# A change to a kernel

A Trainium2 kernel in raw Bass for eight cores. Each change is traced through the code before it is run; then its result is given, and at the end why.

## The inputs

From the reference program:

~~~python
D_MODEL = 1024
BATCH = 4
SEQ = 4096
DEPTH = 1
DEC_BATCH = 16
DEC_SEQ = 16
PAST_LEN = 4096
CHUNK = 64
D_MIX = D_MODEL
D_POOL = D_MIX // 2
D_CONV = D_MIX - D_POOL
POOL_WINDOWS = (2, 4, 8, 16)
N_POOL_GROUPS = len(POOL_WINDOWS)
POOL_GROUP = D_POOL // N_POOL_GROUPS
POOL_HIST = max(POOL_WINDOWS) - 1
CONV_WIDTH = 31
CONV_HIST = CONV_WIDTH - 1
D_IN = 2 * D_POOL + 3 * D_CONV
RMS_EPS = 1e-6
LN_EPS = 1e-5
kernel_name = "hymba_pool_conformer_stream"
def setup_inputs(seed: int = 0) -> dict:
    key = jax.random.key(seed)
    ks = jax.random.split(key, 16)
    f32 = jnp.float32
    nrm = lambda k, s: jax.random.normal(k, s, f32)
    return {
        'x_prompt': nrm(ks[0], (BATCH, SEQ, D_MODEL)),
        'x_sample': nrm(ks[1], (DEC_BATCH, DEC_SEQ, D_MODEL)),
        'cache_pool': nrm(ks[2], (DEPTH, DEC_BATCH, POOL_HIST, D_POOL)),
        'cache_conv': 0.5 * nrm(ks[3], (DEPTH, DEC_BATCH, CONV_HIST, D_CONV)),
        'norm_g': 1.0 + 0.05 * nrm(ks[4], (DEPTH, D_MODEL)),
        'w_in': nrm(ks[5], (DEPTH, D_MODEL, D_IN)) * D_MODEL ** -0.5,
        'pool_mix': nrm(ks[6], (DEPTH, N_POOL_GROUPS, POOL_GROUP, POOL_GROUP)) * POOL_GROUP ** -0.5,
        'pool_scale': 1.0 + 0.1 * nrm(ks[7], (DEPTH, D_POOL)),
        'dw_w': nrm(ks[8], (DEPTH, CONV_WIDTH, D_CONV)) * CONV_WIDTH ** -0.5,
        'dw_b': 0.02 * nrm(ks[9], (DEPTH, D_CONV)),
        'ln_g': 1.0 + 0.05 * nrm(ks[10], (DEPTH, D_CONV)),
        'ln_b': 0.02 * nrm(ks[11], (DEPTH, D_CONV)),
        'pw_w': nrm(ks[12], (DEPTH, D_CONV, D_CONV)) * D_CONV ** -0.5,
        'pw_b': 0.02 * nrm(ks[13], (DEPTH, D_CONV)),
        'w_out': nrm(ks[14], (DEPTH, D_MIX, D_MODEL)) * D_MIX ** -0.5,
        'final_g': 1.0 + 0.05 * nrm(ks[15], (D_MODEL,)),
    }
~~~

## The kernel

This version passes the check below. Parts that the changes do not touch are left out, as marked.

~~~python
import functools
from contextlib import ExitStack
import numpy as np
import concourse.bass as bass
import concourse.mybir as mybir
from concourse.bass_utils import run_bass_kernel_spmd
F32 = mybir.dt.float32
BF16 = mybir.dt.bfloat16
ALU = mybir.AluOpType
AF = mybir.ActivationFunctionType
class Sched:
    def __init__(self, nc):
        self.nc = nc
        self.ops = []
        self.last_w = {}
        self.readers = {}
        self.last_dma = {}
        self.cur_batch = {}
        self.batch_last = {}
        self.over = []
    def op(self, eng, fn, reads=(), writes=(), dma=None, batch=None):
        idx = len(self.ops)
        deps = set()
        for k in reads:
            if k in self.last_w:
                deps.add(self.last_w[k])
        for k in writes:
            if k in self.last_w:
                deps.add(self.last_w[k])
            deps.update(self.readers.get(k, ()))
            if k not in self.last_w:
                for new, olds in self.over:
                    if k.startswith(new):
                        for old in olds:
                            if old in self.last_w:
                                deps.add(self.last_w[old])
                            deps.update(self.readers.get(old, ()))
        same_batch = (batch is not None and self.cur_batch.get(dma) == batch)
        if dma is not None and dma in self.last_dma and not same_batch:
            deps.add(self.last_dma[dma])
        deps.discard(idx)
        self.ops.append(dict(eng=eng, fn=fn, deps=deps, dma=dma, batch=batch))
        if batch is not None:
            self.cur_batch[dma] = batch
            self.batch_last[(dma, batch)] = idx
        if dma is not None:
            self.last_dma[dma] = idx
        for k in writes:
            self.last_w[k] = idx
            self.readers[k] = set()
        for k in reads:
            self.readers.setdefault(k, set()).add(idx)
        return idx
    def emit(self, stack):
# ... lines 55 to 98 left out
        for st in cnt:
            nm = ('d_' + st[1]) if isinstance(st, tuple) else ('e_' + st)
            sems[st] = stack.enter_context(nc.semaphore(nm))
# ... lines 102 to 120 left out
NPH = 16
NQ = 4
TAU = 128
VT = 130
UT = 129
WINS = (2, 4, 8, 16)
NTAP = 31
NG = 64
GCH = 8
NCHUNK = 8
EPS_RMS = 1e-6
EPS_LN = 1e-5
NPP = 145
NHG = 4
NXA = 8
def build_program():
    nc = bass.Bass("TRN2", target_bir_lowering=False)
    def din(name, shape):
        return nc.dram_tensor(name, list(shape), F32, kind="ExternalInput").ap()
    def dout(name, shape):
        return nc.dram_tensor(name, list(shape), F32, kind="ExternalOutput").ap()
# ... lines 142 to 146 left out
    wout_d = din("w_out", (128, 8, 1024))
    pww_d = din("pw_w", (128, 4, 512))
# ... lines 149 to 153 left out
    pp_d = din("pp", (128, NPP))
    id_d = din("ident", (128, 128))
# ... lines 156 to 161 left out
    vd_d = nc.dram_tensor("vdram", [NQ, 512, 4 * VT], BF16, kind="Internal").ap()
    base = (nc.sbuf_base + 63) // 64 * 64
    top = nc.sbuf_usable_end
    with ExitStack() as st:
        def at(off, name, shape, dt):
            n = 1
            for s_ in shape[1:]:
                n *= s_
            n *= 2 if dt == BF16 else 4
            off = (off + 31) // 32 * 32
            assert base + off + n <= top, (name, base + off + n, top)
            return nc.alloc_sbuf_tensor_at(name, list(shape), dt, offset=base + off), off + n
        o = 0
        HT, o = at(o, "HT", (128, NQ, 8, 512), BF16)
        z_win = o
        WIN, o = at(o, "WIN", (128, 20, 1024), BF16)
        WOUT, z = at(z_win, "WOUT", (128, 8, 1024), BF16)
        PWW, z = at(z, "PWW", (128, 4, 512), BF16)
# ... lines 180 to 183 left out
        STG = {}
# ... lines 185 to 190 left out
        MIXC = [None, None]
# ... lines 192 to 195 left out
        U, o = at(o, "U", (128, 4, NPH, UT), F32)
# ... lines 197 to 199 left out
        XA = []
# ... lines 201 to 203 left out
        HG = []
# ... lines 205 to 217 left out
        SGC = [None, None]
# ... lines 219 to 222 left out
        VST = [None, None]
        VST[0], o = at(o, "VST0", (128, 4, 4, VT), BF16)
        VST[1], o = at(o, "VST1", (128, 4, 4, VT), BF16)
        TH = [None, None]
        TH[0], o = at(o, "TH0", (128, 512), F32)
        TH[1], o = at(o, "TH1", (128, 512), F32)
        SGP = [None] * 4
# ... lines 230 to 237 left out
        LT = [None, None, None]
# ... lines 239 to 243 left out
        WT = [None, None, None]
        for k in range(3):
            WT[k], o = at(o, "WT%d" % k, (128, 24, 128), BF16)
        WTAB = [None, None]
# ... lines 248 to 253 left out
        XR = [None] * 4
# ... lines 255 to 258 left out
        o = max(o, z)
        GB, o = at(o, "GB", (128, 1024), F32)
        LNG, z = at(o - 4096, "LNG", (128, 512), F32)
        LNB, z = at(z, "LNB", (128, 512), F32)
        STA, o = at(o, "STA", (64, 512), F32)
        STB, o = at(o, "STB", (64, 512), F32)
        FGB, z = at(z_win + 24576, "FGB", (128, 1024), F32)
        ID32, o = at(o, "ID32", (128, 128), F32)
        IDB, o = at(o, "IDB", (128, 128), BF16)
        PP, o = at(o, "PP", (128, NPP), F32)
        o = (o + 31) // 32 * 32
        NEGH, o = at(o, "NEGH", (128, 4), F32)
# ... lines 271 to 274 left out
        o = (o + 31) // 32 * 32
        IOT, o = at(o, "IOT", (128, 16), F32)
        CNT, o = at(o, "CNT", (128, 16), F32)
        INV, o = at(o, "INV", (128, 4, 16), F32)
# ... lines 279 to 295 left out
        PSB_ = [st.enter_context(nc.psum_tensor("PS%d" % s, [128, 512], F32)) for s in range(8)]
        PSH = [p.bitcast(BF16)[:] for p in PSB_]
        S = Sched(nc)
        k_win = ['WIN%d' % m for m in range(12)]
        k_u = ['U%dq%d' % (c, q) for c in range(4) for q in range(4)] + ['U%dh' % c for c in range(4)]
        k_a = ['XA%d' % k for k in range(NXA)] + ['HG%d' % k for k in range(NHG)] + ['PSA', 'PSB', 'PRS'] + \
            ['THH%d' % c for c in range(4)] + ['SGPH%d' % c for c in range(4)]
# ... lines 303 to 305 left out
        k_v1 = ['VST1c%d' % c for c in range(4)] + ['VST1h']
        k_h0 = ['HT%d' % p for p in range(4)]
        for p in range(8, 16):
            S.over.append(('HT%d' % p, ['STG%d' % m for m in (8, 9, 10, 11)]))
        for m in (12, 16):
            S.over.append(('WIN%d' % m, ['STG%d' % i for i in (0, 4, 1, 5)]))
        for q in range(4):
            S.over.append(('VS%d' % q, ['STG%d' % i for i in (2, 6, 3, 7)]))
        for new, olds in (
                ('WOUT', k_win), ('PWW', k_win), ('DWB', k_win),
                ('MIXC', ['VS%d' % q for q in range(4)]), ('CO', k_u),
                ('PL', k_a), ('PA', k_a), ('PB', k_a), ('SGC', ['PA', 'PB']),
# ... lines 318 to 320 left out
                ('WT', ['XA%d' % k for k in range(4, NXA)]),
                ('LNG', ['GB']), ('LNB', ['GB']), ('FGB', ['WIN12']),
                ('JUNKB', k_h0),
                ('MIXCH', k_h0), ('THLNO', k_h0), ('T16', [])):
# ... lines 325 to 327 left out
        def psum():
            while cnt['ps'] % 8 in held:
                cnt['ps'] += 1
            i = cnt['ps'] % 8
            cnt['ps'] += 1
            return i, 'PS%d' % i
        def r3(ap, a):
            return ap.rearrange("p (a b) -> p a b", a=a)
        def load(dst, src, key, chan, eng='sp', extra=()):
            S.op(eng, lambda e: e.dma_start(out=dst, in_=src), writes=[key] + list(extra), dma=chan)
        def act(out, in_, func, reads, writes, **kw):
            S.op('act', lambda e: e.activation(out=out, in_=in_, func=func, **kw), reads=reads, writes=writes)
        def tt(out, a, b, op, reads, writes, eng='dve'):
            S.op(eng, lambda e: e.tensor_tensor(out=out, in0=a, in1=b, op=op), reads=reads, writes=writes)
        def ts(out, a, s1, op0, reads, writes, s2=None, op1=None, eng='dve'):
            if op1 is None:
                S.op(eng, lambda e: e.tensor_scalar(out=out, in0=a, scalar1=s1, scalar2=None, op0=op0),
                     reads=reads, writes=writes)
            else:
                S.op(eng, lambda e: e.tensor_scalar(out=out, in0=a, scalar1=s1, scalar2=s2, op0=op0, op1=op1),
                     reads=reads, writes=writes)
        def stt(out, a, s, b, op0, op1, reads, writes):
            S.op('dve', lambda e: e.scalar_tensor_tensor(out=out, in0=a, scalar=s, in1=b, op0=op0, op1=op1),
                 reads=reads, writes=writes)
        def mm(out, lhsT, rhs, start, stop, reads, writes):
            S.op('pe', lambda e: e.matmul(out, lhsT=lhsT, rhs=rhs, start=start, stop=stop),
                 reads=reads, writes=writes)
        def tr(out, in_, ident, reads, writes):
            S.op('pe', lambda e: e.transpose(out=out, in_=in_, identity=ident), reads=reads, writes=writes)
        MU, MVB, MVA, MGP, MGC = 8, 0, 4, 12, 16
        wkey = {}
        def load_win(lo, hi, chan):
            for m in range(lo, hi):
                wkey[m] = 'WIN%d' % lo
            S.op('pool', lambda e: e.dma_start(out=WIN[:, lo:hi, :],
                                               in_=win_d[:, lo:hi].rearrange("p m k c -> p m (k c)")),
                 writes=['WIN%d' % lo], dma=chan)
        def stage_win(m, eng):
            load(STG[m][:], win_d[:, m].rearrange("p k c -> p (k c)"), 'STG%d' % m, 'w%d' % m, eng)
        def cast_win(m, eng):
            wkey[m] = 'WIN%d' % m
            S.op(eng, lambda e: e.tensor_copy(out=WIN[:, m, :], in_=STG[m][:]), reads=['STG%d' % m],
                 writes=['WIN%d' % m])
        def wk(m, k):
            return WIN[:, m, k * 128:(k + 1) * 128]
        xt_d = xp_d.rearrange("(t p) d -> p t d", p=NPH)
        def load_x(p, eng='sp'):
            s = p % NXA
            load(XA[s][:], xt_d[p], 'XA%d' % s, 'xa%d' % s, eng)
        def gain():
            S.op('dve', lambda e: e.memset(ONE[:], 1.0), writes=['ONE'])
            for hf in range(2):
                b, bk = psum()
                mm(PSB_[b][:], ONE[:], XH[0:1, hf * 512:(hf + 1) * 512], True, True, ['ONE', 'GROW'], [bk])
                act(GB[:, hf * 512:(hf + 1) * 512], PSB_[b][:], AF.Copy, [bk], ['GB'])
        hg_of = {}
        def stat(i, kind):
            c = i * 4 + kind
            return STAT[:, c:c + 1], 'ST%d' % c
        def rms(i, xt, xk, a, npart, junk, junkk):
            ss, ssk = stat(i, a)
            rs, rsk = stat(i, a + 1)
            S.op('act', lambda e: e.activation(out=junk, in_=xt, func=AF.Square, scale=1.0 / 32.0,
                                               accum_out=ss[0:npart, :]),
                 reads=[xk, 'STAT'], writes=[ssk, junkk])
            ts(ss[0:npart, :], ss[0:npart, :], EPS_RMS, ALU.add, [ssk], [ssk])
            tt(rs[0:npart, :], ss[0:npart, :], NEGH[0:npart, 0:1], ALU.pow, [ssk, 'NEGH', 'STAT'], [rsk], eng='pool')
            return rs, rsk
        def pre(p):
            n = 64 if p == 'h' else 128
            i = 16 if p == 'h' else p
            xt = XH[0:64, :] if p == 'h' else XA[p % NXA][:]
            xk = 'XH' if p == 'h' else 'XA%d' % (p % NXA)
            h = cnt['hg'] % NHG
            cnt['hg'] += 1
            rs, rsk = rms(i, xt, xk, 0, n, HG[h][0:n, :], 'HG%d' % h)
            hg_of[p] = h
            stt(HG[h][0:n, :], xt, rs[0:n, :], GB[0:n, :], ALU.mult, ALU.mult, [xk, rsk, 'GB'], ['HG%d' % h])
        def trans(p):
            n = 64 if p == 'h' else 128
            h = hg_of[p]
            b, bk = psum()
            for k in range(8):
                tr(PSH[b][:, k * n:(k + 1) * n], HG[h][0:n, k * 128:(k + 1) * 128], IDB[0:n, 0:n],
                   ['HG%d' % h, 'IDB'], [bk])
            if p == 'h':
                act(HTH[:], r3(PSH[b][:, 0:512], 8), AF.Copy, [bk], ['HTH'])
            else:
                q, pq = p // 4, p % 4
                act(HT[:, q, :, pq * 128:(pq + 1) * 128], r3(PSH[b], 8), AF.Copy, [bk], ['HT%d' % p])
        def proj(q, m):
            b, bk = psum()
            if q == 'h':
                n = 64 if m < 12 else 32
                for k in range(8):
                    mm(PSB_[b][:, 0:n], wk(m, k), HTH[:, k, 0:n], k == 0, k == 7, [wkey[m], 'HTH'], [bk])
            else:
                hk = ['HT%d' % (4 * q + j) for j in range(4)]
                for k in range(8):
                    mm(PSB_[b][:], wk(m, k), HT[:, q, k, :], k == 0, k == 7, [wkey[m]] + hk, [bk])
            return PSB_[b], bk
        def u_unit(q, c):
            acc, bk = proj(q, MU + c)
            if q == 'h':
                act(US[:, c, :, 16:32], r3(acc[:, 0:32], 2), AF.Copy, [bk], ['USn%d' % c])
                act(U[:, c, :, 0:1], acc[:, 32:64].rearrange("p (a b) -> p a b", b=2)[:, :, 1:2], AF.Copy,
                    [bk], ['U%dh' % c])
            else:
                act(U[:, c, 4 * q:4 * q + 4, 1:UT], r3(acc[:], 4), AF.Copy, [bk], ['U%dq%d' % (c, q)])
        def u_first():
            bs = [psum() for _ in range(4)]
            held.update(b for b, _ in bs)
            def tile(j):
                for c in range(4):
                    for k in range(8):
                        mm(PSB_[bs[c][0]][:, j * 128:(j + 1) * 128], wk(MU + c, k),
                           HT[:, 0, k, j * 128:(j + 1) * 128], k == 0, k == 7, [wkey[MU + c], 'HT%d' % j], [bs[c][1]])
            def out():
                for c in range(4):
                    act(U[:, c, 0:4, 1:UT], r3(PSB_[bs[c][0]][:], 4), AF.Copy, [bs[c][1]], ['U%dq0' % c])
                    held.discard(bs[c][0])
            return tile, out
        def v_unit(q, c):
            acc, bk = proj(q, MVB + c)
            if q == 'h':
                act(THH[:, c, :], acc[:, 0:64], AF.Tanh, [bk], ['THH%d' % c], scale=0.5)
                acc2, bk2 = proj(q, MVA + c)
                stt(VS32[:, c, :, 32:48], r3(THH[:, c, 0:32], 2), 1.0, r3(acc2[:, 0:32], 2), ALU.add, ALU.mult,
                    [bk2, 'THH%d' % c], ['VSn%d' % c])
                stt(VH[:, c, :, :], THH[:, c, 32:64].rearrange("p (a b) -> p a b", b=2), 1.0,
                    acc2[:, 32:64].rearrange("p (a b) -> p a b", b=2), ALU.add, ALU.mult,
                    [bk2, 'THH%d' % c], ['VH%d' % c])
                return
            t = cnt['th'] % 2
            cnt['th'] += 1
            act(TH[t][:], acc[:], AF.Tanh, [bk], ['TH%d' % t], scale=0.5)
            acc2, bk2 = proj(q, MVA + c)
            s = q % 2
            th3, ac3 = r3(TH[t][:], 4), r3(acc2[:], 4)
            stt(VST[s][:, c, :, 2:VT], th3, 1.0, ac3, ALU.add, ALU.mult, [bk2, 'TH%d' % t], ['VST%dc%d' % (s, c)])
            v32 = V32T[:, c, :].rearrange("p (t a) -> p a t", t=2)[:, 4 * q:4 * q + 4, :]
            stt(v32, th3[:, :, 126:128], 1.0, ac3[:, :, 126:128], ALU.add, ALU.mult,
                [bk2, 'TH%d' % t], ['V32T%d_%d' % (q, c)])
        def v_halo(q):
            s = q % 2
            S.op('pool', lambda e: e.tensor_copy(out=VST[s][:, :, :, 0:2], in_=VH[:, :, 4 * q:4 * q + 4, :]),
                 reads=['VH%d' % c for c in range(4)], writes=['VST%dh' % s])
        def v_shuffle(q):
            s = q % 2
            S.op('sp', lambda e: e.dma_start(
                out=vd_d[q].rearrange("(c p) x -> p c x", p=128), in_=VST[s][:].rearrange("p c a x -> p c (a x)")),
                reads=['VST%dc%d' % (s, c) for c in range(4)] + ['VST%dh' % s], writes=['VD%d' % q], dma='vw%d' % s)
            S.op('sp', lambda e: e.dma_start(
                out=VS[32 * q:32 * q + 32, :, :],
                in_=vd_d[q].rearrange("(g j) (a x) -> (j a) g x", j=8, a=4)),
                reads=['VD%d' % q], writes=['VS%d' % q], dma='vr%d' % s)
        def add(out, a, b, rd, wr):
            tt(out, a, b, ALU.add, rd, wr)
        def pool_init():
            for t, k in ((PA, 'PA'), (PB, 'PB')):
                S.op('dve', lambda e, t=t: e.memset(t[:, :, 0:1], 0.0), writes=[k])
        def pool_group(c):
            uk = ['U%dq%d' % (c, q) for q in range(4)] + ['U%dh' % c]
            u3 = U[:, c]
            bufs = [(PA[:], 'PA'), (PB[:], 'PB')]
# ... lines 493 to 495 left out
            def level(dst, dk, src, sk, k):
                add(dst[:, k:16, :], src[:, k:16, :], src[:, 0:16 - k, :], sk, [dk])
                add(dst[:, 0:k, 1:UT], src[:, 0:k, 1:UT], src[:, 16 - k:16, 0:TAU], sk, [dk])
            def last(src, sk):
                stt(PL[:, c, :, :], src[:, :, 1:UT], 1.0 / WINS[c], u3[:, :, 1:UT], ALU.mult, ALU.subtract,
                    sk + uk, ['PL%d' % c])
                tt(T16[:], src[:, :, 1:2].rearrange("p a b -> p (a b)"), INV[:, c, :], ALU.mult,
                   sk + ['INV%d' % c], ['T16'])
                tt(PL[:, c, :, 0:1].rearrange("p a b -> p (a b)"), T16[:],
                   u3[:, :, 1:2].rearrange("p a b -> p (a b)"), ALU.subtract, ['T16'] + uk, ['PL%d' % c])
# ... lines 506 to 514 left out
        def pool_sample():
            for m, w in enumerate(WINS):
                uk = ['USn%d' % m, 'USh%d' % m]
                us = US[:, m]
                src, sk = us, uk
                bufs = [(PSA, 'PSA'), (PSB, 'PSB')]
                k = 1
                n = 0
                lo = 16 - (w - 1)
                while k < w:
                    dst, dk = bufs[n % 2]
                    n += 1
                    lo += k
                    add(dst[:, :, lo:32], src[:, :, lo:32], src[:, :, lo - k:32 - k], sk, [dk])
                    src, sk = dst, [dk]
                    k *= 2
                assert lo == 16
                stt(r3(PLS[:, m, :], 2), src[:, :, 16:32], 1.0 / w, us[:, :, 16:32], ALU.mult, ALU.subtract,
                    sk + uk, ['PLS%d' % m])
        def gp_unit(q, c):
            acc, bk = proj(q, MGP + c)
            b, pk = psum()
            if q == 'h':
                act(SGPH[:, c, :], acc[:, 0:32], AF.Silu, [bk], ['SGPH%d' % c])
                mm(PSB_[b][:, 0:32], PMW[:, c, :], PLS[:, c, :], True, True, ['PMW', 'PLS%d' % c], [pk])
                stt(MIXPH[:, c, :], PSB_[b][:, 0:32], PP[:, c:c + 1], SGPH[:, c, :], ALU.mult, ALU.mult,
                    [pk, 'PP', 'SGPH%d' % c], ['MIXPH%d' % c])
                return
            s = cnt['sgp'] % 4
            cnt['sgp'] += 1
            act(SGP[s][:], acc[:], AF.Silu, [bk], ['SGP%d' % s])
            plq = PL[:, c, 4 * q:4 * q + 4, :].rearrange("p a b -> p (a b)")
            mm(PSB_[b][:], PMW[:, c, :], plq, True, True, ['PMW', 'PL%d' % c], [pk])
            stt(plq, PSB_[b][:], PP[:, c:c + 1], SGP[s][:], ALU.mult, ALU.mult,
                [pk, 'PP', 'SGP%d' % s], ['MIXP%d_%d' % (q, c)])
        def load_wt(ch):
            S.op('pool', lambda e: e.dma_start(out=WTAB[ch % 2][:].rearrange("p a b -> p (a b)"), in_=wt_d[:, ch, :]),
                 writes=['WTAB%d' % (ch % 2)], dma='wtab%d' % (ch % 2))
        def build_wt(ch):
            s = ch % 3
            for j in range(8):
                act(WT[s][:, :, j * 16:(j + 1) * 16], WTAB[ch % 2][:], AF.Copy, ['PP', 'WTAB%d' % (ch % 2)],
                    ['WT%d_%d' % (s, j)], scale=PP[:, 13 + j:14 + j])
            if ch + 2 < NCHUNK:
                load_wt(ch + 2)
        vsk = ['VS%d' % q for q in range(4)]
        def conv_chunk(ch):
            s = ch % 3
            for hf in range(2):
                b, bk = psum()
                for gl in range(4):
                    g = ch * 8 + hf * 4 + gl
                    for bb in range(3):
                        mm(PSB_[b][:, gl * 128:(gl + 1) * 128], VS[:, g, 2 - bb:2 - bb + 128],
                           WT[s][:, (hf * 4 + gl) * 3 + bb, :], bb == 0, bb == 2,
                           vsk + ['WT%d_%d' % (s, j) for j in range(8)], [bk])
                c0 = (ch * 8 + hf * 4) * 8
                tt(CO[:, :, c0:c0 + 32], PSB_[b][:].rearrange("p (c t) -> p t c", t=16),
                   DWB[:, c0:c0 + 32].unsqueeze(1).to_broadcast([128, 16, 32]),
                   ALU.add, [bk, 'DWB'], ['CO%d_%d' % (ch, hf)])
        cok = ['CO%d_%d' % (ch, hf) for ch in range(8) for hf in range(2)]
        def conv_sample(cs):
            for c in cs:
                dw = PP[:, 21 + 31 * c:21 + 31 * c + 31]
                for s in range(2):
                    row = VS32[:, c, s, 2:33]
                    win = bass.AP(row.tensor, row.offset, [list(row.ap[0]), [1, 16], [1, NTAP]])
                    tt(PRODS[:, s], win, dw.unsqueeze(1).to_broadcast([128, 16, NTAP]), ALU.mult,
                       ['VSn%d' % c, 'VSh%d' % c, 'PP'], ['PRS'])
                S.op('dve', lambda e, c=c: e.tensor_reduce(
                    out=COS[:, c, :], in_=PRODS[:].rearrange("p s t k -> p (s t) k"),
                    axis=mybir.AxisListType.X, op=ALU.add),
                    reads=['PRS'], writes=['CS%d' % c])
                ts(COS[:, c, :], COS[:, c, :], 0.5, ALU.mult, ['CS%d' % c, 'PP'], ['CS%d' % c],
                   s2=PP[:, 4 + c:5 + c], op1=ALU.add)
        def ln_stats(q):
            for p in range(4 * q, 4 * q + 4):
                S.op('dve', lambda e, p=p: e.bn_stats(out=BNS[:, p, :], in_=CO[:, p, :]),
                     reads=cok, writes=['BNS%d' % p])
            for p in range(4 * q, 4 * q + 4):
                S.op('dve', lambda e, p=p: e.bn_aggr(out=MV[:, p, :], in_=BNS[:, p, :]),
                     reads=['BNS%d' % p], writes=['MV%d' % q])
            ln_rs(MV[:, 4 * q:4 * q + 4, 1:2].rearrange("p a b -> p (a b)"), RLN[:, 4 * q:4 * q + 4], 'MV%d' % q,
                  'RLN%d' % q, 128, 4)
        def ln_rs(var, rs, mk, rk, n, w):
            ts(rs, var, EPS_LN, ALU.add, [mk], [rk])
            tt(rs, rs, NEGH[0:n, 0:w], ALU.pow, [rk, 'NEGH'], [rk], eng='pool')
        def ln_apply_p(q, pq):
            p = 4 * q + pq
            ln_tile(CO[:, p, :], MV[:, p, 0:1], RLN[:, p:p + 1], 128, LNO[:, pq, :], 'LNO%d' % pq,
                    cok + ['MV%d' % q], 'RLN%d' % q)
        def ln_apply(q):
            for pq in range(4):
                ln_apply_p(q, pq)
        def ln_h():
            b, bk = psum()
            for c in range(4):
                tr(PSB_[b][0:32, c * 128:(c + 1) * 128], COS[:, c, :], ID32[:], ['CS%d' % c, 'ID32'], [bk])
            S.op('dve', lambda e: e.bn_stats(out=BNS[0:32, 16, :], in_=PSB_[b][0:32, :]), reads=[bk], writes=['BNS16'])
            S.op('dve', lambda e: e.bn_aggr(out=MV[0:32, 16, :], in_=BNS[0:32, 16, :]), reads=['BNS16'],
                 writes=['MVh'])
            ln_rs(MV[0:32, 16, 1:2], RLN[0:32, 16:17], 'MVh', 'RLNh', 32, 1)
            ln_tile(PSB_[b][0:32, :], MV[0:32, 16, 0:1], RLN[0:32, 16:17], 32, LNOH[:], 'LNOH', [bk, 'MVh'], 'RLNh')
        def lno_trans_h():
            b, bk = psum()
            for c in range(4):
                tr(PSH[b][:, c * 32:(c + 1) * 32], LNOH[:, c * 128:(c + 1) * 128], IDB[0:32, 0:32],
                   ['LNOH', 'IDB'], [bk])
            act(LNOTH[:].rearrange("p a b -> p (a b)"), PSH[b][:, 0:128], AF.Copy, [bk], ['THLNO'])
        def ln_tile(src, mean, rs, n, dst, dk, rd, rk):
            t = cnt['lt'] % 3
            cnt['lt'] += 1
            lt, lk = LT[t][0:n, :], 'LT%d' % t
            stt(lt, src, mean, LNG[0:n, :], ALU.subtract, ALU.mult, rd + ['LNG'], [lk])
            stt(lt, lt, rs, LNB[0:n, :], ALU.mult, ALU.add, [lk, rk, 'LNB'], [lk])
            act(dst, lt, AF.Silu, [lk], [dk])
        def lno_trans(q):
            for cc in range(2):
                b, bk = psum()
                for c in range(2):
                    for pq in range(4):
                        tr(PSH[b][:, c * 512 + pq * 128:c * 512 + pq * 128 + 128],
                           LNO[:, pq, (cc * 2 + c) * 128:(cc * 2 + c + 1) * 128], IDB[:],
                           ['LNO%d' % pq, 'IDB'], [bk])
                act(LNOT[:, cc * 2:cc * 2 + 2, :].rearrange("p a b -> p (a b)"), PSH[b], AF.Copy, [bk],
                    ['LNOT%d' % cc])
        def pw(q):
            s = q if q == 'h' else q % 2
            n = 32 if q == 'h' else 512
            src = LNOTH if q == 'h' else LNOT
            for m in range(4):
                b, bk = psum()
                for c in range(4):
                    mm(PSB_[b][:, 0:n], PWW[:, c, m * 128:(m + 1) * 128], src[:, c, 0:n], c == 0, c == 3,
                       ['PWW', 'THLNO' if q == 'h' else 'LNOT%d' % (c // 2)], [bk])
                dst = MIXCH[:, m, :] if q == 'h' else MIXC[s][:, m, :]
                sg = SGCH[:, m, :] if q == 'h' else SGC[s][:, m, :]
                stt(dst, PSB_[b][:, 0:n], PP[:, 8 + m:9 + m], sg, ALU.add, ALU.mult,
                    [bk, 'PP', ('SGCH_%d' % m if q == 'h' else 'SGC%s_%d' % (s, m))], [('MIXCH_%d' % m if q == 'h' else 'MIXC%s_%d' % (s, m))] )
        def gc_unit(q, m):
            acc, bk = proj(q, MGC + m)
            if q == 'h':
                act(SGCH[:, m, :], acc[:, 0:32], AF.Silu, [bk], ['SGCH_%d' % m])
            else:
                act(SGC[q % 2][:, m, :], acc[:], AF.Silu, [bk], ['SGC%d_%d' % (q % 2, m)])
        def load_xr(p):
            s = p % 4
            load(XR[s][:], xt_d[p], 'XR%d' % s, 'xr%d' % s, 'sp')
        def out_mm(p, nh):
            b, bk = psum()
            n = 32 if p == 'h' else 128
            for e_ in range(8):
                if p == 'h':
                    lh = MIXPH[:, e_, :] if e_ < 4 else MIXCH[:, e_ - 4, :]
                    lk = 'MIXPH%d' % e_ if e_ < 4 else 'MIXCH_%d' % (e_ - 4)
                else:
                    q, pq = p // 4, p % 4
                    if e_ < 4:
                        lh, lk = PL[:, e_, p, :], 'MIXP%d_%d' % (q, e_)
                    else:
                        lh, lk = MIXC[q % 2][:, e_ - 4, pq * 128:(pq + 1) * 128], 'MIXC%d_%d' % (q % 2, e_ - 4)
                mm(PSB_[b][0:n, :], lh, WOUT[:, e_, nh * 512:(nh + 1) * 512], e_ == 0, e_ == 7, [lk, 'WOUT'], [bk])
            xr, xk = (XH[0:32, :], 'XH') if p == 'h' else (XR[p % 4][:], 'XR%d' % (p % 4))
            tt(xr[:, nh * 512:(nh + 1) * 512], PSB_[b][0:n, :], xr[:, nh * 512:(nh + 1) * 512], ALU.add,
               [bk, xk], [xk])
        def fin(p):
            n = 32 if p == 'h' else 128
            i = 16 if p == 'h' else p
            xr, xk = (XH[0:32, :], 'XH') if p == 'h' else (XR[p % 4][:], 'XR%d' % (p % 4))
            return rms(i, xr, xk, 2, n, JUNKB[0:n, :], 'JUNKB')
        def fin2(p, rs, rsk):
            n = 32 if p == 'h' else 128
            xr, xk = (XH[0:32, :], 'XH') if p == 'h' else (XR[p % 4][:], 'XR%d' % (p % 4))
            stt(xr, xr, rs[0:n, :], FGB[0:n, :], ALU.mult, ALU.mult, [xk, rsk, 'FGB'], [xk])
            if p == 'h':
                S.op('sp', lambda e: e.dma_start(out=ys_d, in_=xr), reads=[xk], writes=['o_ys'], dma='st_s')
            else:
                S.op('sp', lambda e: e.dma_start(
                    out=yp_d.rearrange("(t p) d -> p t d", p=NPH)[p], in_=xr),
                    reads=[xk], writes=['o_yp%d' % p], dma='st%d' % (p % 4))
        def state_rows(src, nrows, scale, dst, stg, stgk, reads, okey, chan):
            b, bk = psum()
            for c in range(4):
                tr(PSB_[b][0:nrows, c * 128:(c + 1) * 128], src(c), ID32[:], reads(c) + ['ID32'], [bk])
            act(stg[0:nrows, :], PSB_[b][0:nrows, :], AF.Copy, [bk], [stgk], scale=scale)
            S.op('sp', lambda e: e.dma_start(out=dst, in_=stg[0:nrows, :]), reads=[stgk], writes=[okey], dma=chan)
        def state_out(kind):
            if kind == 'ss_pool':
                for s in range(2):
                    state_rows(lambda c, s=s: US[:, c, s, 17:32], 15, 1.0, ss_pool_d[s * 15:(s + 1) * 15, :],
                               (STA, STB)[s], ('STA', 'STB')[s], lambda c: ['USn%d' % c], 'o_ssp%d' % s,
                               ('st_a', 'st_b')[s])
            elif kind == 'ss_conv':
                for s in range(2):
                    state_rows(lambda c, s=s: VS32[:, c, s, 18:48], 30, 0.5, ss_conv_d[s * 30:(s + 1) * 30, :],
                               (STA, STB)[s], ('STA', 'STB')[s], lambda c: ['VSn%d' % c, 'VSh%d' % c],
                               'o_ssc%d' % s, ('st_a', 'st_b')[s])
            elif kind == 'sp_pool':
                state_rows(lambda c: U[:, c, 1:16, TAU:UT].rearrange("p a b -> p (a b)"), 15, 1.0, sp_pool_d,
                           STA, 'STA', lambda c: ['U%dq%d' % (c, q) for q in range(4)], 'o_spp', 'st_a')
            else:
                state_rows(lambda c: V32T[:, c, 2:32], 30, 0.5, sp_conv_d, STB, 'STB',
                           lambda c: ['V32T%d_%d' % (q, c) for q in range(4)], 'o_spc', 'st_b')
        def cache_prep():
            for m in range(4):
                b, bk = psum()
                tr(PSB_[b][:, 0:30], STA[0:30, m * 128:(m + 1) * 128], ID32[0:30, 0:30], ['STA', 'ID32'], [bk])
                act(US[:, m, :, 1:16], r3(PSB_[b][:, 0:30], 2), AF.Copy, [bk], ['USh%d' % m])
            for c in range(4):
                b, bk = psum()
                tr(PSB_[b][:, 0:60], STB[0:60, c * 128:(c + 1) * 128], ID32[0:60, 0:60], ['STB', 'ID32'], [bk])
                act(VS32[:, c, :, 2:32], r3(PSB_[b][:, 0:60], 2), AF.Copy, [bk],
                    ['VSh%d' % c], scale=2.0)
        JUNKB = at(0, "JUNKB", (128, 1024), BF16)[0]
        S.op('pool', lambda e: e.memset(NEGH[:], -0.5), writes=['NEGH'])
        S.op('pool', lambda e: e.memset(STAT[:], 0.0), writes=['STAT'])
        load(ID32[:], id_d, 'ID32', 'c_id')
        load(XH[0:1, :], ng_d, 'GROW', 'c_gb', 'act')
        load_x(0)
        stage_win(8, 'act')
        stage_win(9, 'sp')
        stage_win(10, 'act')
        load_x(1)
        stage_win(11, 'sp')
        load_x(2)
        load_x(3)
        stage_win(0, 'sp')
        stage_win(4, 'sp')
        load_x(4)
        load_x(5)
        stage_win(1, 'sp')
        stage_win(5, 'sp')
        load_x(6)
        load_x(7)
        stage_win(2, 'sp')
        stage_win(6, 'sp')
        S.op('sp', lambda e: e.dma_start(out=PP[:], in_=pp_d), writes=['PP'], dma='c_pp')
        S.op('dve', lambda e: e.tensor_copy(out=IDB[:], in_=ID32[:]), reads=['ID32'], writes=['IDB'])
        gain()
        load(XH[:], xh_d, 'XH', 'c_xh', 'sp', ['GROW'])
        stage_win(3, 'sp')
        stage_win(7, 'sp')
        load(STA[0:30, :], cpool_d, 'STA', 'c_sta')
        load(STB[0:60, :], cconv_d, 'STB', 'c_stb')
        S.op('pool', lambda e: e.iota(IOT[:], [[1, 16]], base=0, channel_multiplier=0,
                                      allow_small_or_imprecise_dtypes=True), writes=['IOT'])
        utile, uout = u_first()
        pre(0)
        pre(1)
        cast_win(8, 'dve')
        cast_win(9, 'dve')
        trans(0)
        pre(2)
        cast_win(10, 'dve')
        cast_win(11, 'dve')
        trans(1)
        utile(0)
        pre(3)
        cast_win(0, 'pool')
        cast_win(4, 'pool')
        trans(2)
        utile(1)
        for p in range(8, 12):
            load_x(p)
        pre(4)
        cast_win(1, 'pool')
        cast_win(5, 'pool')
        trans(3)
        utile(2)
        pre(5)
        utile(3)
        uout()
        trans(4)
        v_unit(0, 0)
        pre(6)
        cast_win(2, 'pool')
        cast_win(6, 'pool')
        trans(5)
        v_unit(0, 1)
        pre(7)
        cast_win(3, 'pool')
        cast_win(7, 'pool')
        for p in range(12, 16):
            load_x(p)
        trans(6)
        v_unit(0, 2)
        pre('h')
        trans(7)
        v_unit(0, 3)
        pre(8)
        trans('h')
        u_unit(1, 0)
        for c in range(4):
            u_unit('h', c)
        for c in range(4):
            v_unit('h', c)
        v_halo(0)
        v_shuffle(0)
        S.op('pool', lambda e: e.dma_start(out=PMW[:], in_=pmw_d), writes=['PMW'], dma='wpm')
        load_win(12, 16, 'wgp')
        load_win(16, 20, 'wgc')
        pre(9)
        trans(8)
        u_unit(1, 1)
        pre(10)
        trans(9)
        u_unit(1, 2)
        pre(11)
        trans(10)
        u_unit(1, 3)
        pre(12)
        trans(11)
        cache_prep()
        pre(13)
        u_unit(2, 0)
        trans(12)
        pre(14)
        u_unit(2, 1)
        trans(13)
        pre(15)
        u_unit(2, 2)
        trans(14)
        u_unit(2, 3)
        v_halo(1)
        v_unit(1, 0)
        trans(15)
        v_unit(1, 1)
        pool_sample()
        ts(CNT[:], IOT[:], PP[:, 12:13], ALU.add, ['IOT', 'PP'], ['CNT'], s2=1.0, op1=ALU.add)
        for m, w in enumerate(WINS):
            ts(INV[:, m, :], CNT[:], float(w), ALU.min, ['CNT'], ['INV%d' % m])
            S.op('dve', lambda e, m=m: e.reciprocal(out=INV[:, m, :], in_=INV[:, m, :]),
                 reads=['INV%d' % m], writes=['INV%d' % m])
        for c in (3, 2, 1, 0):
            u_unit(3, c)
            conv_sample((c,))
        state_out('ss_pool')
        for c in range(4):
            gp_unit('h', c)
        for c in range(4):
            gc_unit('h', c)
        load_wt(0)
        load_wt(1)
        pool_init()
        pg = iter([x for c in (3, 2, 1, 0) for x in pool_group(c)])
        def pooling(n):
            for _ in range(n):
                f = next(pg, None)
                if f is not None:
                    f()
        v_unit(1, 2)
        pooling(1)
        v_unit(1, 3)
        v_shuffle(1)
        pooling(1)
        load(LNG[:], rows_d[0:1, :].partition_broadcast(128), 'LNG', 'c_gb')
        load(LNB[:], rows_d[1:2, :].partition_broadcast(128), 'LNB', 'c_pp')
        state_out('ss_conv')
        v_halo(2)
        for c in range(4):
            v_unit(2, c)
            if c in (0, 2):
                build_wt(c // 2)
            pooling(1)
        v_shuffle(2)
        v_halo(3)
        for c in range(4):
            v_unit(3, c)
            if c == 0:
                build_wt(2)
            pooling(1)
        v_shuffle(3)
        S.op('pool', lambda e: e.dma_start(out=PWW[:], in_=pww_d), writes=['PWW'], dma='wpm')
        S.op('pool', lambda e: e.dma_start(out=WOUT[:], in_=wout_d), writes=['WOUT'], dma='wgp')
        load(DWB[:], rows_d[2:3, :].partition_broadcast(128), 'DWB', 'c_sta')
        for q in range(4):
            gp_unit(q, 3)
            pooling(1)
        state_out('sp_pool')
        for q in range(4):
            gp_unit(q, 2)
            pooling(1)
        pooling(20)
        ch = 0
        for c in (1, 0):
            for q in range(4):
                conv_chunk(ch)
                if ch + 3 < NCHUNK:
                    build_wt(ch + 3)
                ch += 1
                gp_unit(q, c)
        load(FGB[:], fg_d.partition_broadcast(128), 'FGB', 'c_stb')
        for p in range(4):
            load_xr(p)
        ln_stats(0)
        for m in range(4):
            gc_unit(0, m)
        ln_apply(0)
        ln_h()
        state_out('sp_conv')
        ln_stats(1)
        for m in range(4):
            gc_unit(1, m)
        lno_trans(0)
        pw(0)
        lno_trans_h()
        pw('h')
        ln_apply_p(1, 0)
        ln_apply_p(1, 1)
        pend = None
        def fin_pend():
            fin2(*pend)
            if pend[0] != 'h' and pend[0] + 4 < NPH:
                load_xr(pend[0] + 4)
        for q in range(4):
            for pq in range(4):
                p = 4 * q + pq
                out_mm(p, 0)
                if pend is not None:
                    fin_pend()
                out_mm(p, 1)
                pend = (p,) + fin(p)
                if q < 2:
                    gc_unit(q + 2, pq)
                if pq == 2 and q < 3:
                    lno_trans(q + 1)
                if q < 3 and pq < 2:
                    ln_apply_p(q + 1, pq + 2)
                if q < 2 and pq == 1:
                    ln_stats(q + 2)
                if q < 2 and pq >= 2:
                    ln_apply_p(q + 2, pq - 2)
            if q == 1:
                out_mm('h', 0)
                fin_pend()
                out_mm('h', 1)
                pend = ('h',) + fin('h')
            if q < 3:
                pw(q + 1)
        fin_pend()
        outs = ['o_ys', 'o_ssp0', 'o_ssp1', 'o_ssc0', 'o_ssc1', 'o_spp', 'o_spc']
        outs += ['o_yp%d' % p for p in range(NPH)]
        S.op('sp', None, reads=outs)
        info = S.emit(st)
        info['sbuf'] = base + o_end
        info['top'] = top
    return nc, info
_CACHE = {}
def _get_program():
    if 'nc' not in _CACHE:
        _CACHE['nc'], _CACHE['info'] = build_program()
    return _CACHE['nc']
def _pack_pp(inp, pos0):
    pp = np.zeros((128, NPP), np.float32)
    def col4(v):
        return np.ascontiguousarray(np.asarray(v, np.float32).reshape(4, 128).T)
    pp[:, 0:4] = col4(inp['pool_scale'][0])
    pp[:, 4:8] = col4(inp['dw_b'][0])
    pp[:, 8:12] = col4(inp['pw_b'][0])
    pp[:, 12] = pos0
    r = np.arange(128)
    pp[r, 13 + (r % 32) // 4] = 0.5
    dw = np.asarray(inp['dw_w'][0], np.float32)
# ... lines 978 to 1046 left out
~~~

## The check

Each version is built for the chip and then run in the instruction-level simulator with its race detector on. The run must end, and the outputs must be finite and agree with the reference within bounds. A version can fail by a data race, a semaphore race, a deadlock, NaN or inf, wrong values, a read of memory that it has not written, or a refusal by the build. The simulator fills memory that was never written with NaN and refuses most reads of bytes that still belong to an earlier tile. The race detector takes semaphore waits and drains, with what follows from them, as order. Queue order serves between TensorE's matmuls and transposes, except in the row-tile case below; on another engine it does not order a compute instruction's write after an earlier compute instruction's read, whatever the distance. It also counts as data races, when nothing orders them, two engines on one PSUM bank and 32-partition quadrant, reads included; two matmuls from different row tiles of one tiling mode into one bank and quadrant; and two Pool instructions in which different Q7 cores both read or both write the same 16 partitions, the cores being counted from each operand's start partition. A wait on an engine's compute instruction covers its earlier compute instructions. Most reads of SBUF or PSUM bytes last written under another tensor's name are refused, padding included.

## Change 1, to the kernel above

~~~diff
--- before.py
+++ after.py
@@ -379,7 +379,8 @@
             for hf in range(2):
                 b, bk = psum()
                 mm(PSB_[b][:], ONE[:], XH[0:1, hf * 512:(hf + 1) * 512], True, True, ['ONE', 'GROW'], [bk])
-                act(GB[:, hf * 512:(hf + 1) * 512], PSB_[b][:], AF.Copy, [bk], ['GB'])
+                S.op('dve', lambda e, b=b, hf=hf: e.tensor_copy(out=GB[:, hf * 512:(hf + 1) * 512], in_=PSB_[b][:]),
+                     reads=[bk], writes=['GB'])
         hg_of = {}
         def stat(i, kind):
             c = i * 4 + kind
@@ -434,17 +435,19 @@
                     [bk], ['U%dh' % c])
             else:
                 act(U[:, c, 4 * q:4 * q + 4, 1:UT], r3(acc[:], 4), AF.Copy, [bk], ['U%dq%d' % (c, q)])
-        def u_first():
+        def u_tiles(q):
             bs = [psum() for _ in range(4)]
             held.update(b for b, _ in bs)
-            def tile(j):
-                for c in range(4):
+            def tile(j, cs=(0, 1, 2, 3)):
+                for c in cs:
                     for k in range(8):
                         mm(PSB_[bs[c][0]][:, j * 128:(j + 1) * 128], wk(MU + c, k),
-                           HT[:, 0, k, j * 128:(j + 1) * 128], k == 0, k == 7, [wkey[MU + c], 'HT%d' % j], [bs[c][1]])
+                           HT[:, q, k, j * 128:(j + 1) * 128], k == 0, k == 7, [wkey[MU + c], 'HT%d' % (4 * q + j)],
+                           [bs[c][1]])
             def out():
                 for c in range(4):
-                    act(U[:, c, 0:4, 1:UT], r3(PSB_[bs[c][0]][:], 4), AF.Copy, [bs[c][1]], ['U%dq0' % c])
+                    act(U[:, c, 4 * q:4 * q + 4, 1:UT], r3(PSB_[bs[c][0]][:], 4), AF.Copy, [bs[c][1]],
+                        ['U%dq%d' % (c, q)])
                     held.discard(bs[c][0])
             return tile, out
         def v_unit(q, c):
@@ -728,113 +731,100 @@
         JUNKB = at(0, "JUNKB", (128, 1024), BF16)[0]
         S.op('pool', lambda e: e.memset(NEGH[:], -0.5), writes=['NEGH'])
         S.op('pool', lambda e: e.memset(STAT[:], 0.0), writes=['STAT'])
-        load(ID32[:], id_d, 'ID32', 'c_id')
+        S.op('pool', lambda e: e.iota(IOT[:], [[1, 16]], base=0, channel_multiplier=0,
+                                      allow_small_or_imprecise_dtypes=True), writes=['IOT'])
         load(XH[0:1, :], ng_d, 'GROW', 'c_gb', 'act')
+        load(ID32[:], id_d, 'ID32', 'c_id', 'act')
         load_x(0)
-        stage_win(8, 'act')
+        stage_win(8, 'sp')
         stage_win(9, 'sp')
-        stage_win(10, 'act')
         load_x(1)
+        stage_win(10, 'sp')
         stage_win(11, 'sp')
         load_x(2)
         load_x(3)
-        stage_win(0, 'sp')
-        stage_win(4, 'sp')
-        load_x(4)
-        load_x(5)
-        stage_win(1, 'sp')
-        stage_win(5, 'sp')
-        load_x(6)
-        load_x(7)
-        stage_win(2, 'sp')
-        stage_win(6, 'sp')
-        S.op('sp', lambda e: e.dma_start(out=PP[:], in_=pp_d), writes=['PP'], dma='c_pp')
+        for m in (0, 4, 1, 5, 2, 6, 3, 7):
+            stage_win(m, 'sp')
         S.op('dve', lambda e: e.tensor_copy(out=IDB[:], in_=ID32[:]), reads=['ID32'], writes=['IDB'])
         gain()
         load(XH[:], xh_d, 'XH', 'c_xh', 'sp', ['GROW'])
-        stage_win(3, 'sp')
-        stage_win(7, 'sp')
+        for p in range(4, 8):
+            load_x(p)
+        S.op('sp', lambda e: e.dma_start(out=PP[:], in_=pp_d), writes=['PP'], dma='c_pp')
         load(STA[0:30, :], cpool_d, 'STA', 'c_sta')
         load(STB[0:60, :], cconv_d, 'STB', 'c_stb')
-        S.op('pool', lambda e: e.iota(IOT[:], [[1, 16]], base=0, channel_multiplier=0,
-                                      allow_small_or_imprecise_dtypes=True), writes=['IOT'])
-        utile, uout = u_first()
+        utile, uout = u_tiles(0)
         pre(0)
-        pre(1)
         cast_win(8, 'dve')
         cast_win(9, 'dve')
+        pre(1)
         trans(0)
-        pre(2)
+        utile(0, (0, 1))
         cast_win(10, 'dve')
         cast_win(11, 'dve')
+        pre(2)
         trans(1)
-        utile(0)
+        utile(0, (2, 3))
         pre(3)
-        cast_win(0, 'pool')
-        cast_win(4, 'pool')
         trans(2)
         utile(1)
+        trans(3)
+        utile(2)
+        utile(3)
+        uout()
         for p in range(8, 12):
             load_x(p)
+        for m in (0, 4, 1, 5, 2, 6, 3, 7):
+            cast_win(m, 'pool')
+        for c in range(4):
+            v_unit(0, c)
+        pre('h')
         pre(4)
-        cast_win(1, 'pool')
-        cast_win(5, 'pool')
-        trans(3)
-        utile(2)
+        trans('h')
         pre(5)
-        utile(3)
-        uout()
-        trans(4)
-        v_unit(0, 0)
-        pre(6)
-        cast_win(2, 'pool')
-        cast_win(6, 'pool')
-        trans(5)
-        v_unit(0, 1)
-        pre(7)
-        cast_win(3, 'pool')
-        cast_win(7, 'pool')
-        for p in range(12, 16):
-            load_x(p)
-        trans(6)
-        v_unit(0, 2)
-        pre('h')
-        trans(7)
-        v_unit(0, 3)
-        pre(8)
-        trans('h')
-        u_unit(1, 0)
-        for c in range(4):
-            u_unit('h', c)
         for c in range(4):
             v_unit('h', c)
         v_halo(0)
         v_shuffle(0)
+        utile, uout = u_tiles(1)
+        trans(4)
+        pre(6)
+        trans(5)
+        utile(0)
+        pre(7)
+        trans(6)
+        utile(1)
+        for p in range(12, 16):
+            load_x(p)
+        pre(8)
+        trans(7)
+        utile(2)
+        pre(9)
+        utile(3)
+        uout()
         S.op('pool', lambda e: e.dma_start(out=PMW[:], in_=pmw_d), writes=['PMW'], dma='wpm')
         load_win(12, 16, 'wgp')
         load_win(16, 20, 'wgc')
-        pre(9)
         trans(8)
-        u_unit(1, 1)
+        for c in range(4):
+            u_unit('h', c)
         pre(10)
         trans(9)
-        u_unit(1, 2)
         pre(11)
         trans(10)
-        u_unit(1, 3)
+        cache_prep()
         pre(12)
         trans(11)
-        cache_prep()
+        u_unit(2, 0)
         pre(13)
-        u_unit(2, 0)
+        u_unit(2, 1)
         trans(12)
         pre(14)
-        u_unit(2, 1)
+        u_unit(2, 2)
         trans(13)
         pre(15)
-        u_unit(2, 2)
+        u_unit(2, 3)
         trans(14)
-        u_unit(2, 3)
         v_halo(1)
         v_unit(1, 0)
         trans(15)
@@ -847,12 +837,10 @@
                  reads=['INV%d' % m], writes=['INV%d' % m])
         for c in (3, 2, 1, 0):
             u_unit(3, c)
-            conv_sample((c,))
+            gp_unit('h', c)
+            gc_unit('h', c)
+        conv_sample((0, 1))
         state_out('ss_pool')
-        for c in range(4):
-            gp_unit('h', c)
-        for c in range(4):
-            gc_unit('h', c)
         load_wt(0)
         load_wt(1)
         pool_init()
@@ -867,6 +855,7 @@
         v_unit(1, 3)
         v_shuffle(1)
         pooling(1)
+        conv_sample((2, 3))
         load(LNG[:], rows_d[0:1, :].partition_broadcast(128), 'LNG', 'c_gb')
         load(LNB[:], rows_d[1:2, :].partition_broadcast(128), 'LNB', 'c_pp')
         state_out('ss_conv')
@@ -884,8 +873,6 @@
                 build_wt(2)
             pooling(1)
         v_shuffle(3)
-        S.op('pool', lambda e: e.dma_start(out=PWW[:], in_=pww_d), writes=['PWW'], dma='wpm')
-        S.op('pool', lambda e: e.dma_start(out=WOUT[:], in_=wout_d), writes=['WOUT'], dma='wgp')
         load(DWB[:], rows_d[2:3, :].partition_broadcast(128), 'DWB', 'c_sta')
         for q in range(4):
             gp_unit(q, 3)
@@ -895,6 +882,8 @@
             gp_unit(q, 2)
             pooling(1)
         pooling(20)
+        S.op('pool', lambda e: e.dma_start(out=PWW[:], in_=pww_d), reads=['VS3'], writes=['PWW'], dma='wpm')
+        S.op('pool', lambda e: e.dma_start(out=WOUT[:], in_=wout_d), reads=['VS3'], writes=['WOUT'], dma='wgp')
         ch = 0
         for c in (1, 0):
             for q in range(4):
@@ -913,14 +902,16 @@
         ln_h()
         state_out('sp_conv')
         ln_stats(1)
-        for m in range(4):
+        for m in range(3):
             gc_unit(1, m)
         lno_trans(0)
+        gc_unit(1, 3)
         pw(0)
         lno_trans_h()
         pw('h')
         ln_apply_p(1, 0)
         ln_apply_p(1, 1)
+        ln_apply_p(1, 2)
         pend = None
         def fin_pend():
             fin2(*pend)
@@ -936,21 +927,23 @@
                 pend = (p,) + fin(p)
                 if q < 2:
                     gc_unit(q + 2, pq)
+                if pq == 1 and q < 3:
+                    lno_trans(q + 1)
                 if pq == 2 and q < 3:
-                    lno_trans(q + 1)
-                if q < 3 and pq < 2:
-                    ln_apply_p(q + 1, pq + 2)
+                    pw(q + 1)
+                if q < 3 and pq == 0:
+                    ln_apply_p(q + 1, 3)
                 if q < 2 and pq == 1:
                     ln_stats(q + 2)
                 if q < 2 and pq >= 2:
                     ln_apply_p(q + 2, pq - 2)
+                if q < 2 and pq == 3:
+                    ln_apply_p(q + 2, 2)
             if q == 1:
                 out_mm('h', 0)
                 fin_pend()
                 out_mm('h', 1)
                 pend = ('h',) + fin('h')
-            if q < 3:
-                pw(q + 1)
         fin_pend()
         outs = ['o_ys', 'o_ssp0', 'o_ssp1', 'o_ssc0', 'o_ssc1', 'o_spp', 'o_spc']
         outs += ['o_yp%d' % p for p in range(NPH)]
~~~

### Trace

1. The hunks, in order.
   - `gain` copies PSUM to GB on DVE.
   - `u_first` becomes `u_tiles(q)`, holding four banks.
   - The start reorders the loads of ID32, STG, XA and PP, the iota of IOT, and the casts, `pre`/`trans` and the h units.
   - `gp_unit('h')` and `gc_unit('h')` interleave with `u_unit(3, c)`, followed by `conv_sample((0, 1))`.
   - `conv_sample((2, 3))` goes after two `pooling(1)` calls; it touches PRODS and COS.
   - The PWW and WOUT loads go after pooling, with `reads=['VS3']`.
   - In the tail, `ln_apply_p`, `lno_trans` and `pw` shift over LNO, LNOT, MIXC and SGC.

2. `gain`. The operands are an fp32 PSUM read and an fp32 SBUF write on VectorE, and one tensor from PSUM is legal. The lambda binds `b` and `hf`. `reads=[bk]` waits for the matmul, and `pre` reads 'GB'. The XH load writes both 'XH' and 'GROW', so it follows the two matmuls that read row 0. This closes.

3. `u_tiles`. Does an open accumulation group lose its bits? Each `tile` finishes k = 0..7 for one column range before the next range in that bank starts. The Trainium skill's PSUM page says a first matmul clears bits over the bank, not data, so finished columns keep their sums. `utile(0, (0, 1))` follows the casts of 8 and 9, and `utile(0, (2, 3))` follows those of 10 and 11, so each `wkey` exists. For q=1, `utile(0)` needs HT4, `utile(1)` HT5, `utile(2)` HT6 and `utile(3)` HT7, and `trans(4)` to `trans(7)` each come first. Four held banks leave four to rotate, and `out` frees them.

4. HG slots. `pre` runs 0,1,2,3,h,4,5,6,7,8,9,..., giving slots 0,1,2,3,0,1,2,3,0,1,2. `pre(7)` takes slot 0 after `trans('h')`, `pre(8)` takes slot 1 after `trans(4)`, `pre(9)` takes slot 2 after `trans(5)`, and `pre(15)` takes slot 0 after `trans(7)` and `trans(11)`. No `hg_of` entry is overwritten before its transpose.

5. XA slots and staging. `load_x(8..11)` takes slots 0..3 after `pre(0..3)`, and `load_x(12..15)` takes 4..7 after `pre(7)`. HT8 onwards overlays STG8..11, cast long before `trans(8)`. VS0 is first written in `v_shuffle(0)`, after the casts of 2, 6, 3 and 7. WIN12 and WIN16 are loaded after the casts of 0, 4, 1 and 5. The `over` entries find those readers.

6. The h units. `pool_sample` comes after `u_unit('h')` and `cache_prep`, so USn and USh exist, and PLS exists before `gp_unit('h', c)`. SGPH is last used before `pool_init`. This closes.

7. `conv_sample((2, 3))`. It writes `PRODS[:, s]` under 'PRS'. The list `k_a` names 'PRS' beside XA, HG, 'PSA', 'PSB', 'THH' and 'SGPH', and `('PL', k_a), ('PA', k_a), ('PB', k_a)` declare that PL, PA and PB take over that window. In the old order every PRS access preceded `pool_init`. Now `pool_init` memsets PA and PB, and two `pooling(1)` calls run before PRODS is written again. Is anything ordering the second use after the pool buffers?

8. The rule in `S.op` is one-way. The overlay search runs only under `if k not in self.last_w`, and only for keys starting with PL, PA or PB. 'PRS' is in `last_w` from `conv_sample((0, 1))`, and no `over` entry has 'PRS' as the new name. For c=2, s=0 the multiply depends on VSn2, VSh2, PP and the old PRS write and reader, all older than the PA and PB writes. No dependency on 'PA' or 'PB' is produced.

9. Bytes. The placement lines are left out, so the exact offsets are not certain. Sizes that can be formed: PL as 4·16·128 BF16 is 16384 B, and PA and PB as 16·129 F32 are 8256 B each, 32896 B in all. Four XA are 16384 B and four HG 8192 B. WT overlays XA4..7 and must live beside PA, which suggests that the PL/PA/PB window holds XA0..3, HG and then the small temporaries. With PSA and PSB at 256 B each, PRODS would begin near 25088 and PB cover 24640 to 32896. PRODS as 2·16·31 F32 is 3968 B, inside PB.

10. What is live. Group c=3 has window 16, hence levels 1, 2, 4 and 8; `pool_group` is partly left out, but PA and PB alternate. If each item is one level, two items leave level 1 in PA and level 2 in PB. The last add writes `dst[:, 0:2, 1:UT]`, about 24644 to 25672 on that layout, and the first PRODS multiply writes 25088 to 27072. On that layout these overlap. The second add waits on the first through 'PB', but nothing waits on the second before the multiply. The Trainium skill's Vector page says that the flush between ops is not a visibility fence, and queue order on DVE does not serve the checker as order. The two DVE accesses are unordered.

11. Further on, the next level reads the whole of PB as source, where PRODS has left its products. That is a read of bytes last written under another name, and the pooled values would be wrong as well. It comes later than the unordered write. The later `tensor_reduce` and `ts` waits come after the first multiply and do not order it behind the second add.

12. PWW and WOUT. All readers of WIN0..11 end with `v_unit(3, 3)`, and `over` on `k_win` covers them. The added `reads=['VS3']` only delays the loads. Both are issued before `pw(0)` and `out_mm`.

13. Tail. For q=0: `ln_apply_p(1, 3)` at pq 0, `lno_trans(1)` at pq 1, `pw(1)` at pq 2 reading SGC[1], whose four gates are done. `gc_unit(2, pq)` writes SGC[0], already read by `pw(0)`. LNO0 for q=2 is rewritten at pq 2, after `lno_trans(1)`. For q=1, `ln_apply_p(2, 3)` precedes `lno_trans(2)`. For q=2, `ln_apply_p(3, 3)` precedes `lno_trans(3)` and `pw(3)`. `pw(q+1)` writes the other MIXC slot, whose readers belong to q−1. This closes.

14. Weighing. The one place that stays open is PRODS, written after the buffers declared to overlay it have gone live, with no key linking them. The declared overlay is strong evidence of shared bytes; the offsets are not printed. If they are shared as reconstructed, the unordered DVE write against the PB level is met first, and the refused read of PB follows. The forecast is a data race, with the foreign-bytes read as the nearest alternative.

Verdict before the run: it fails with a data race (chance of passing: 10 in 100).

### Result

The version read memory that it had not written, or went out of bounds.

~~~text
RuntimeError: Attempt to read data for sbuf tensor PB_80 (id: 43) accessed memory that's potentially conflicting with
  - PRODS_75 (line 173, 
~~~

## Trying a fix

Steps 7, 8 and 11 found it: PB_80 (id: 43) is the pool buffer being read, and PRODS_75 the foreign writer from `conv_sample((2, 3))`. The message is cut after line 173. The multiplies must precede `pool_init`, whose `over` search collects 'PRS'.

~~~diff
--- before.py
+++ after.py
@@ -842,4 +842,5 @@
         conv_sample((0, 1))
         state_out('ss_pool')
+        conv_sample((2, 3))
         load_wt(0)
         load_wt(1)
@@ -856,5 +857,4 @@
         v_shuffle(1)
         pooling(1)
-        conv_sample((2, 3))
         load(LNG[:], rows_d[0:1, :].partition_broadcast(128), 'LNG', 'c_gb')
         load(LNB[:], rows_d[1:2, :].partition_broadcast(128), 'LNB', 'c_pp')
~~~

All PRODS accesses now come before the first write of PA, PB and PL, so those first writes depend on the last 'PRS' write and its reader. The split around `state_out('ss_pool')` and the rest of the change stay. VSn, VSh and PP are ready there, and no storage is added. The remaining risk is a second fault in the reordered start or tail, hidden until now; the printed keys show none. Chance of passing: 88 in 100.

The patched version passed the check.

The run confirms that the refused read is gone and that no second fault shows; the patched version was not run on a chip. The patch cures the fault. It gives up issuing channels 2 and 3 of `conv_sample` among the first pooling items. "The multiplies must precede `pool_init`" is too strong: by the code, a place after PB's last pooling use might also serve, with an edge of its own. That was not tried.

## Why change 1 failed

The rule is about contents: bytes that a new owner has filled and will still read are not free for their old owner. It comes from the `k_a` overlays and from the simulator's refusal of bytes last written under another name. An edge at the late place would not have saved the data. Before change 1, all four `conv_sample((c,))` calls stood ahead of `pool_init()`.

A chip would be harmed as well: the code puts both tensors on the same bytes, so pooled values would be computed from convolution products. That chip result was not run.

The trace in hindsight. Step 14 went wrong: "the unordered DVE write against the PB level is met first, and the refused read of PB follows". It rested on step 9's reconstructed offsets for the overlap of the PRODS write with the second add. Step 11 had already found the read of foreign bytes. On step 10's reading of the items, that read follows from program order on one DVE queue: the PRODS write stands between the level that fills PB and the one that reads it. It needs shared bytes but no particular timing and no missing wait, whereas the race in step 10 also needed the PRODS write to meet the bytes of the second add. Without that overlap, what is left is the refused read. No race was reported.

Step 9's offsets remain a reconstruction; the message confirms only that PRODS and PB share bytes. Step 8's "no `over` entry has 'PRS' as the new name" also goes beyond the print, since some entries are left out; its result stands without it, because 'PRS' is already in `last_w`. Step 10's use of the skill's Vector page also reaches too far: the page states the point for a read after a write, so it does not support a write-after-write race on the chip.

To carry over. When a call that writes a scratch tensor moves past the first write of a tensor declared to overlay it, check whether the new owner will still read the shared bytes before it rewrites them; if so most such reads of foreign bytes are refused, unless an unordered pair that shares bytes, at least one of them a write, is met first.
